# A change to a kernel

A Trainium2 kernel in raw Bass. Each change is traced through the code before it is run; then its result is given, and at the end why.

## The inputs

From the reference program:

~~~python
D_MODEL = 1024
BATCH = 1
SEQ = 512
DEPTH = 1
HEAD_DIM = 64
A_HEADS = 8
A_KV_HEADS = 2
A_WINDOW = 128
B_HEADS = 8
B_KV_GROUPS = 2
CMP_BLOCK = 32
CMP_STRIDE = 16
CMP_HIDDEN = 256
SLC_BLOCK = 64
SLC_TOPK = 16
NSA_WINDOW = 512
NUM_BUCKETS = 32
MAX_DISTANCE = 128
D_FF = 2816
CONV_WIDTH = 3
Q_BLOCK = 128
EPS = 1e-6
NEG = -1e30
BIG = 1e30
A_Q_DIM = A_HEADS * HEAD_DIM
A_KV_DIM = A_KV_HEADS * HEAD_DIM
B_Q_DIM = B_HEADS * HEAD_DIM
B_KV_DIM = B_KV_GROUPS * HEAD_DIM
B_GATE_DIM = 3 * B_HEADS
IN_SPLITS = (A_Q_DIM, A_KV_DIM, A_KV_DIM, B_Q_DIM, B_KV_DIM, B_KV_DIM, B_KV_DIM, B_KV_DIM, B_KV_DIM, B_KV_DIM, B_GATE_DIM, D_MODEL, D_MODEL)
IN_DIM = sum(IN_SPLITS)
IN_OFFSETS = tuple(int(o) for o in np.cumsum(IN_SPLITS)[:-1])
MEM_TOKENS = 256
ROPE_THETA = 10000.0
RMS_EPS = 1e-6
NEG_INF = -1e30
MLA_HEADS = 8
Q_LORA = 256
KV_LORA = 128
MLA_NOPE = 64
MLA_ROPE = 32
MLA_QK = MLA_NOPE + MLA_ROPE
MLA_V = 64
MLA_W = MLA_HEADS * MLA_V
DIFF_HEADS = 4
DIFF_D = 32
def setup_inputs(seed=0):
    out = dict(first_inputs(seed))
    for name, value in second_inputs(seed + 1).items():
        if name != "x":
            out[name + "_2"] = value
    return out
def setup_inputs(seed=0):
    import zlib
    import numpy as np
    out = dict(_drawn_inputs(seed))
    spreads = {}
    factors = {'norm_mix': 8.0,
     'attn_sinks': 8.0,
     'cmp_pos_k': 8.0,
     'norm_ffn': 3.42,
     'conv_b': 6.588,
     'norm_g_2': 8.0,
     'mla_q_norm_g_2': 8.0,
     'mla_kv_norm_g_2': 8.0,
     'mla_qn_g_2': 8.0,
     'mla_kn_g_2': 8.0,
     'diff_qn_g_2': 8.0,
     'diff_kn_g_2': 8.0,
     'diff_lambda_2': 3.683,
     'diff_subln_g_2': 8.0,
     'mem_norm_g_2': 8.0,
     'mem_qn_g_2': 8.0,
     'mem_kn_g_2': 8.0}
    for name, (base, spread) in spreads.items():
        noise = np.random.default_rng([zlib.crc32(name.encode()), seed]).standard_normal(out[name].shape)
        drawn = base * np.exp(spread * noise) if base else spread * noise
        out[name] = __import__('jax').numpy.asarray(drawn.astype(out[name].dtype))
    for name, factor in factors.items():
        out[name] = (out[name] * factor).astype(out[name].dtype)
    return out
~~~

## The kernel

This version passes the check below. Parts that the changes do not touch are left out, as marked.

~~~python
import math
import numpy as np
import concourse.bass as bass
from concourse import mybir
F = mybir.dt.float32
R = mybir.dt.float32r
I32 = mybir.dt.int32
ALU = mybir.AluOpType
ACT = mybir.ActivationFunctionType
AX = mybir.AxisListType
P = 128
SEQ = 512
NT = SEQ // P
D = 1024
KT = D // P
DH = 64
NH = 8
# ... lines 18 to 22 left out
NF = D_FF // P
# ... lines 24 to 29 left out
def fills(i):
    return FILL.get(i, []) + TAIL.get(i, [])
# ... lines 32 to 36 left out
         ("down", 12), ("mem", 4), ("down2", 12), ("tail", 25), ("wout2", 8)]
UNIT = {}
NU = 0
for _n, _c in _PLAN:
# ... lines 41 to 47 stand in the diff
    return UNIT["tail"] + TAIL_UNITS.index(name)
def gc_unit(kind, n):
    return UNIT["gc"] + GC.index((kind, n))
def ua_bank(n):
# ... lines 52 to 54 left out
COL = {}
# ... lines 56 to 75 left out
def build(nc, t, out):
    from contextlib import ExitStack
    ctx = ExitStack()
    with ctx:
# ... lines 80 to 83 left out
        with nc.sbuf_tensor("X", [P, KT, SEQ], F) as X:
            pass
        XR = sb("XR", [P, KT, SEQ], R)
        x_keep = nc.dram_tensor("x_keep", [P, KT, SEQ], F, kind="Internal").ap()
        with nc.sbuf_tensor("FX", [P, 8, SEQ], F) as FX:
# ... lines 89 to 91 left out
        with nc.sbuf_tensor("HF", [P, KT, SEQ], F) as HF:
            pass
        HHI = sb("HHI", [P, KT, SEQ], R)
        HLO = sb("HLO", [P, KT, SEQ], R)
        with nc.sbuf_tensor("BF", [P, 24, SEQ], F) as BF:
# ... lines 97 to 132 left out
        def hi(tile):
            return BHI[:, tile, :] if tile < 24 else HHI[:, tile - 24, :] if tile < 32 else XR[:, 2 * (tile - 32), :]
        def lo(tile):
            return BLO[:, tile, :] if tile < 24 else HLO[:, tile - 24, :] if tile < 32 else XR[:, 2 * (tile - 32) + 1, :]
        def part(w, tile):
            return (hi, lo)[w](tile)
# ... lines 139 to 142 left out
        def whole(tile, n=1):
# ... lines 144 to 153 left out
        split_hi, split_lo, unit_used = sem("split_hi"), sem("split_lo"), sem("unit_used")
        consts, dve_step, act_step = sem("consts"), sem("dve_step"), sem("act_step")
        n_sq, n_acc, n_tot, n_rin, n_rstd, n_hi, n_lo, scaled = [sem("norm_" + s) for s in
            ("sq", "acc", "tot", "rin", "rstd", "hi", "lo", "scaled")]
        SCALED = dict(proj=0, merge=11, ffn=19, z=19 + 2 * NF)
# ... lines 159 to 178 left out
        h_tok, h_sq, h_v, h_rin, h_rs, h_nrm, h_tr, h_hi, h_lo = [sem("head_" + s) for s in
# ... lines 180 to 182 left out
        stacked = [sem(f"stacked{h}") for h in range(4)]
        paired = [sem(f"paired{h}") for h in range(4)]
        diag = sem("diag")
        x_fin, x_out, x_in, m_tok = sem("x_fin"), sem("x_out"), sem("x_in"), sem("m_tok")
        ATT = {g: {s: sem(f"{g}_{s}") for s in
# ... lines 188 to 191 left out
        LATE_ORDER = [("mla", 0), ("mla", 1), ("diff", 0), ("mla", 2), ("mla", 3), ("diff", 1), ("mla", 4), ("diff", 2),
                      ("mla", 5), ("diff", 3), ("mla", 6), ("mem", 0), ("mem", 1), ("mem", 2), ("mem", 3), ("mla", 7)]
        CAUSAL = dict(spans=[(0, 128), (0, 256), (0, 384), (0, 512)], place=[(0, 0), (2, 0), (0, 128), (1, 0)],
                      groups=[[1], [0, 2], [3]])
# ... lines 196 to 202 left out
        KC = 0
# ... lines 204 to 219 left out
        ab = []
        heads = [(0, r, g) for r in range(4) for g in range(2)] + [(1, r, g) for r in range(4) for g in range(2)]
        for y, (blk, r, g) in enumerate(heads):
            rows = slice(g * DH, g * DH + DH)
            base = dict(qs=part(g, 4 * blk + r), y=y, rows=rows, ytile=4 * blk + r, bank=6 + y % 2, bias=y, h=4 * g + r, scale=DH ** -0.5)
            if blk == 0:
                ab.append(dict(base, kind="bias", ks=[part(w, K_AT[8][g]) for w in (0, 1)], v=[vtok(w, 0) for w in (0, 1)],
                               nkb=4, kb=window_kb, b0=[128, 0, 0, 0], sink=True, first=True, last=True, **WINDOW))
            else:
                for b, tile in ((1, 9), (2, 10)):
                    ab.append(dict(base, kind="bias", ks=[part(w, K_AT[tile][g]) for w in (0, 1)],
                                   v=[vtok(w, b) for w in (0, 1)], nkb=4, kb=causal_kb,
                                   b0=[384 - 128 * q_ for q_ in range(4)], gate=12 * g + 3 * r + b,
                                   first=b == 1, last=b == 2, **(WITH_CMP if b == 1 else CAUSAL)))
# ... lines 234 to 241 stand in the diff
                dv = whole(DV, 2).rearrange("p (t n) -> p t n", t=NT)
                dm.append(dict(kind="bias", h=h, stack=STACK[h][2 * m:2 * m + 2],
                               v=lambda kb, h=h, dv=dv: dv[:, kb, (h // 2) * P:(h // 2 + 1) * P],
                               nkb=4, kb=causal_kb, b0=[384 - 128 * q_ for q_ in range(4)], scale=32 ** -0.5,
                               y=h, rows=slice(64 * (h % 2), 64 * (h % 2) + 64), ytile=Y_DM + h // 2, ztile=4 + h // 2,
                               bank=6 + h % 2, first=m == 1, last=m == 1, mode=("hold", "sub")[m], diff=True, **CAUSAL))
        for h in range(4):
            rows = slice(64 * (h % 2), 64 * (h % 2) + 64)
            mv = whole(MV).rearrange("p (t n) -> p t n", t=2)
            dm.append(dict(kind="bias", b0=[0, 0, 0, 0], h=h, pair=(lo(24 + h), lo(28 + h)),
                           v=lambda kb, h=h, mv=mv: mv[:, kb, (h // 2) * P:(h // 2 + 1) * P],
                           nkb=2, kb=lambda kb: (0, SEQ), scale=64 ** -0.5, y=4 + h, rows=rows,
                           ytile=Y_MEM + h // 2, ztile=6 + h // 2, bank=6 + h % 2, first=True, last=True, **MEMORY))
        mla = []
        for h in range(NH):
            mla.append(dict(kind="bias", q=[part(w, LQ + h)[0:96] for w in (0, 1)],
                            k=[part(w, LK[h])[0:96] for w in (0, 1)],
# ... lines 259 to 262 left out
        LATE = [m for n, h in LATE_ORDER for m in (dm[2 * h:2 * h + 2] if n == "diff" else dm[8 + h:9 + h] if n == "mem" else [mla[h]])]
        for n, m in enumerate([m for m in LATE if m["last"]]):
            m["y"], m["bank"] = n, 6 + n % 2
        for maps in (ab, LATE):
            n = ng = nt = 0
            s_bank, t_bank = {}, {}
            for i, m in enumerate(maps):
                m["g0"], m["t0"] = ng, nt
                m["s_free"], m["t_free"] = [], []
                for g, qs in enumerate(m["groups"]):
                    b = m["place"][qs[0]][0]
                    m["s_free"].append(s_bank.get(b))
                    ng += 1
                    s_bank[b] = ("biased", ng)
                    if m.get("mode") != "hold":
                        m["t_free"].append(t_bank.get(b))
                        nt += 1
                        t_bank[b] = nt
# ... lines 281 to 287 stand in the diff
                m["n"] = n
                if maps is LATE and not m.get("diff"):
                    m["yf"] = 1 + len([n for n in maps[:i] if "yf" in n])
                at, m["p"] = 0, []
                for k0, nk in m["spans"]:
                    m["p"].append(at)
                    at += nk
        for m in LATE:
            m["pack"] = True
        GROUP = {"ab": (ab, PT_AB), "late": (LATE, PT_DM)}
        def diff_tile(maps, i):
# ... lines 299 to 309 stand in the diff
                return prob_cmp(m)[:, 32 * (q - 4):32 * (q - 3)]
            return prob(m)[:, m["p"][q]:m["p"][q] + m["spans"][q][1]]
        def prob_cmp(m):
            return YT[:, (m["i"] // 2 % 2) * P:(m["i"] // 2 % 2 + 1) * P]
# ... lines 314 to 333 left out
        def late(g, tiles, kpart, bank, tb):
# ... lines 335 to 346 left out
        SQUARES_OF = [n for n, h in enumerate(HEADS) if not h["mla"]]
# ... lines 348 to 363 left out
        PACK = HF[:, :, :].rearrange("p a b -> p (a b)")
# ... lines 365 to 368 left out
        def turned_aps(m, pt, q, w):
# ... lines 370 to 379 left out
            for k1, k2 in cuts:
                at = PACK[:, pt + packed(m, k1, q):pt + packed(m, k1, q) + P]
# ... lines 382 to 384 left out
        def turned_block(m, pt, kb, w):
# ... lines 386 to 388 left out
            at = pt + packed(m, kb, q0 // P)
# ... lines 390 to 403 left out
        def _(sp):
            sp.dma_start(RAW[:, 0, :], t["wstream"][0]).then_inc(raw_loaded[0], 16)
            sp.dma_start(TBL[0:NBUCKET, :], t["table"]).then_inc(ld_tbl, 16)
            sp.dma_start(FX[0:NBUCKET + 1, :, :].rearrange("p a b -> p (a b)")[:, 0:OH], t["onehot"]).then_inc(ld_oh, 16)
            sp.dma_start(RAW[:, 1, :], t["wstream"][1]).then_inc(raw_loaded[1], 16)
            sp.dma_start(RW[:, :], bass.AP(t["rows"].tensor, 0, [[0, P], [1, NROW]])).then_inc(ld_small, 16)
            sp.dma_start(POS[:, :], t["pos"]).then_inc(ld_small, 16)
            w = t["wstream"]
            for c in range(2, UNIT["wout"] + 1):
                sp.wait_ge(split_lo, c - 1)
# ... lines 414 to 432 left out
                sp.dma_start(dst, src).then_inc(raw_loaded[c % 2], 16)
            def stream_pairs(first, last, back):
                with sp.Fori(first, last) as i:
                    for s in range(2):
                        sp.wait_ge(split_lo, 2 * i + (s - 1))
                        sp.dma_start(RAW[:, s, :], t["wstream"][2 * i + (s - back)]).then_inc(raw_loaded[s], 16)
            def stream_one(c, at):
                sp.wait_ge(split_lo, c - 1)
                sp.dma_start(RAW[:, c % 2, :], w[at]).then_inc(raw_loaded[c % 2], 16)
            stream_pairs((UNIT["wout"] + 1) // 2, UNIT["mem"] // 2, 0)
            stream_one(UNIT["mem"] - 1, UNIT["mem"] - 1)
            for c in range(4):
# ... lines 445 to 472 stand in the diff
            for c in range(UNIT["tail"] // 2 * 2, NPOS):
                at = c - 4 if c < UNIT["tail"] else c - 2
                if UNIT["tail"] <= c < UNIT["wout2"]:
                    name = TAIL_UNITS[c - UNIT["tail"]]
# ... lines 477 to 482 stand in the diff
        @block.gpsimd
        def _(pool):
            pool.memset(IDN[:, :], 0.0)
            pool.memset(TRI[:, :], 0.0)
# ... lines 487 to 499 left out
            def low_half(i, s):
                pool.wait_ge(split_hi, 2 * i + (s + 1))
                pool.tensor_tensor(WLO[:, s, :], RAW[:, s, :], WHI[:, s, :].bitcast(F), ALU.subtract).then_inc(split_lo, 1)
# ... lines 503 to 511 left out
            def widest(name, m, done):
                pool.wait_ge(ATT[name]["normed"], m["n0"] + 1)
                ap = prob_of(m, 3)
                pool.tensor_scalar(ap, ap, stat(m, WT)[:, 3:4], None, ALU.mult).then_inc(done, 1)
            at = 2
            for i in range(8, len(ab)):
                ahead = UNIT["ua"] + 2 + len([n for n in UA_FILL if n + 1 < i and UA_FILL[n] % 2])
                if ahead > at:
                    low_halves(at, ahead)
                    at = ahead
# ... lines 522 to 525 left out
            for m in LATE:
# ... lines 527 to 536 left out
                elif "pair" in m:
                    pool.wait_ge(ATT["late"]["normed"], m["n0"] + 1)
# ... lines 539 to 544 left out
        def _(act):
            chain = Chain(act, act_step)
            def stream(c, n=0, i=0):
                if isinstance(c, int) and n == 0 and c >= NPOS:
                    return
                act.wait_ge(raw_loaded[c % 2], 16 * (c // 2 + 1) + 8 * n * i)
                if c >= 2 or n:
                    act.wait_ge(unit_used, (c - 1) + n * i)
                act.activation(WHI[:, c % 2, :], RAW[:, c % 2, :], ACT.Copy).then_inc(split_hi, 1)
            def used(c, n=0, i=0):
                act.wait_ge(unit_used, (c + 1) + n * i)
# ... lines 556 to 572 left out
            for j in range(4):
                act.dma_start(X[:, 2 * j:2 * j + 2, :], t["xT"][:, 2 * j:2 * j + 2, :]).then_inc(ld_x[j], 16)
            stream(0)
            act.wait_ge(ld_cols, 16)
            for kt in range(KT):
                if kt % 2 == 0:
                    act.wait_ge(ld_x[kt // 2], 16)
                act.activation(HHI[:, kt, :], X[:, kt, :], ACT.Copy, scale=col("g_mix", kt)).then_inc(n_hi, 1)
# ... lines 581 to 650 left out
            def gate_a(n):
                act.wait_ge(ga_done, n + 1)
                act.activation(X[:, n, :], X[:, n, :], ACT.Tanh, scale=0.5).then_inc(ga_sig, 1)
# ... lines 654 to 663 left out
            def attention(name):
                maps, pts = GROUP[name]
                A = ATT[name]
                for i in range(-1, len(maps) + (3 if name == "late" else 2)):
# ... lines 668 to 672 left out
                    if 0 <= i - 1 < len(maps) and maps[i - 1].get("mode") != "hold":
# ... lines 674 to 683 left out
                        for g, qs in enumerate(m["groups"]):
                            act.wait_ge(A["turned"], m["t0"] + g + 1)
# ... lines 686 to 699 left out
                    if name == "ab" and i == LATE_K:
                        act.wait_ge(A["scores"], ab[8]["g0"])
# ... lines 702 to 705 left out
                    if i + 1 < len(maps):
# ... lines 707 to 714 left out
                        if m.get("sink"):
# ... lines 716 to 718 left out
                        if name == "late" and i == -1:
                            act.wait_ge(lam_sum, 1)
                            act.activation(LAM[:, 2:4], LAM[:, 0:2], ACT.Exp).then_inc(lam_exp, 1)
                            used(tail("ukv"))
                            for tk in range(NT):
                                act.activation(whole(LV[tk]), PS[:, (4, 5, 6, 7)[tk], :], ACT.Copy).then_inc(vm_hi, 1)
# ... lines 725 to 734 stand in the diff
                        if "bias" in m and m["last"] and m["bias"] + 1 < 16 and m["bias"] >= 1:
                            act.wait_ge(A["biased"], m["g0"])
                            bias_load(m["bias"] + 1)
                    if name == "ab":
# ... lines 739 to 742 left out
                    if name == "ab" and UA_FILL.get(i - 1, 0) % 2:
# ... lines 744 to 746 left out
                    if tile is not None:
                        act.wait_ge(dm_y, tile + 1)
                        act.activation(hi(Y_DM + tile), YT, ACT.Copy).then_inc(dm_hi, 1)
                    if 0 <= i - 2 < len(maps) and maps[i - 2]["last"]:
                        m = maps[i - 2]
                        rows, yt = m["rows"], hi(m["ytile"])
                        act.wait_ge(A["pv"], m["n"])
                        if name == "ab":
                            act.activation(yt[rows, :], PS[rows, m["bank"], :], ACT.Copy).then_inc(A["y_hi"], 1)
                        elif m.get("diff"):
                            if m["h"] == 2:
                                act.wait_ge(dm_lo, 1)
                            act.activation(YT[rows, :], PS[rows, m["bank"], :], ACT.Copy).then_inc(A["y_hi"], 1)
# ... lines 760 to 762 left out
                        else:
                            act.wait_ge(A["y_f"], m["yf"])
                            act.activation(yt[rows, :], PS[rows, m["bank"], :], ACT.Copy).then_inc(A["y_hi"], 1)
            attention("ab")
            u = UNIT["merge"]
            for j in range(4):
                s = j % 2
                for e in range(2):
                    act.wait_ge(scaled, SCALED["merge"] + 2 * j + e + 1)
# ... lines 772 to 778 left out
                for e in range(2):
                    act.wait_ge(merge_dve, 6 * j + 3 + e)
                    act.activation(hi(14 + 2 * j + e), FX[:, 4 + 2 * e + s, :], ACT.Copy).then_inc(merge_act, 1)
                    act.dma_start(X[:, 2 * j + e, :], t["xT"][:, 2 * j + e, :]).then_inc(ld_xr, 16)
# ... lines 783 to 793 left out
            def ffn(i):
                for s in range(2):
                    pair = 2 * i + s
                    for e in range(2):
# ... lines 798 to 800 left out
                        act.wait_ge(scaled, 4 * i + (SCALED["ffn"] + 2 * s + e + 1))
                        if not isinstance(i, int):
                            act.wait_ge(ffn_dve, 12 * i + (6 * s - 12 + 5))
                        at = COL["conv"] + 4 * e + 8 * s
# ... lines 805 to 832 left out
            def square_free(k):
                at = SQUARES_OF.index(k)
# ... lines 835 to 909 left out
            for o in (0, 4):
                act.dma_start(x_keep[:, o:o + 4, :], X[:, o:o + 4, :]).then_inc(x_out, 16)
# ... lines 912 to 931 left out
            def silu(names):
                for z in names:
                    act.wait_ge(scaled, SCALED["z"] + 1 + ZS.index(z))
                    n = int(z[1])
                    act.activation(FX[:, n, :], FX[:, n, :], ACT.Silu).then_inc(z_done, 1)
            used(tail("u4"))
            mla_squares(2)
            head_root(2)
            used(tail("d3"))
# ... lines 941 to 946 left out
            stream(UNIT["tail"] + 12)
            stream(UNIT["tail"] + 13)
            used(tail("u5"))
            mla_squares(4)
# ... lines 951 to 961 stand in the diff
            head_root(5)
            head_hi(4)
            stream(UNIT["tail"] + 18)
            head_root(6)
# ... lines 966 to 968 left out
            used(tail("uk7"))
# ... lines 970 to 985 left out
            for n in range(KT):
                act.wait_ge(y_out, n + 1)
                act.dma_start(out[:, n, :], X[:, n, :]).then_inc(stored, 16)
            act.wait_ge(stored, 16 * KT)
        @block.vector
        def _(dve):
            chain = Chain(dve, dve_step)
            link = chain.link
            def norm_tile(k, i, s):
                dve.wait_ge(n_hi, 2 * i + (8 * k + s + 1))
                dve.scalar_tensor_tensor(out=tile_at(HLO, i, s), in0=tile_at(X, i, s), scalar=gain_at(NORM_GAIN[k], i, s),
                                         in1=tile_at(HHI, i, s).bitcast(F), op0=ALU.mult, op1=ALU.subtract).then_inc(n_lo, 1)
# ... lines 998 to 1007 left out
            def scale(bank):
                dve.tensor_tensor(PS[:, bank, :], PS[:, bank, :], RSTD, ALU.mult).then_inc(scaled, 1)
# ... lines 1010 to 1013 left out
            def weight_low(c):
# ... lines 1015 to 1017 left out
                dve.tensor_tensor(WLO[:, c % 2, :], RAW[:, c % 2, :], WHI[:, c % 2, :].bitcast(F), ALU.subtract).then_inc(split_lo, 1)
            weight_low(0)
            dve.wait_ge(ld_cols, 16)
            for kt in range(KT):
                dve.wait_ge(n_hi, kt + 1)
                dve.scalar_tensor_tensor(out=HLO[:, kt, :], in0=X[:, kt, :], scalar=col("g_mix", kt),
                                         in1=HHI[:, kt, :].bitcast(F), op0=ALU.mult, op1=ALU.subtract).then_inc(n_lo, 1)
# ... lines 1025 to 1041 left out
            for c in range(11):
                dve.wait_ge(unit_used, UNIT["proj"] + c + 1)
# ... lines 1044 to 1046 left out
                if c < 8:
                    low_from_psum(hi(c)[64:128, :], hi(c)[0:64, :], ps[0:64, :])
                    low_from_psum(lo(c)[0:64, :], lo(c)[64:128, :], ps[64:128, :]).then_inc(proj_out, 1)
                else:
                    for g in range(2 if c == 8 else 1):
                        rows = slice(64 * g, 64 * g + 64)
# ... lines 1053 to 1056 left out
            for c in (11, 12):
                dve.wait_ge(unit_used, UNIT["proj"] + c + 1)
# ... lines 1059 to 1063 left out
            def blocks(w):
                for g in range(2):
                    rows = slice(64 * g, 64 * g + 64)
# ... lines 1067 to 1077 left out
            def gate_a(n, c):
                dve.wait_ge(unit_used, c + 1)
                dve.tensor_tensor(X[:, n, :], PS[:, GA_BANK[n], :], RSTD, ALU.mult).then_inc(ga_done, 1)
# ... lines 1081 to 1085 left out
            for tk in range(NT):
                dve.wait_ge(v_hi, NT + 1)
                dve.scalar_tensor_tensor(out=vl[:, tk, :], in0=PS[:, 4 + tk, 0:384], scalar=RT[:, tk:tk + 1],
                                         in1=vh[:, tk, :].bitcast(F), op0=ALU.mult, op1=ALU.subtract).then_inc(v_lo, 1)
            blocks_low(1)
            dve.wait_ge(cb_built, 2)
            link(dve.memset(FX[:, 0, :], 0.0))
            gate_a(0, gc_unit("ga", 0))
# ... lines 1094 to 1101 stand in the diff
                    dve.wait_ge(ld_cmp, 16 * NH)
                if "bias" in m and m["first"]:
                    y = m["bias"]
                    dve.wait_ge(ld_bias[y % 2], 16 * (y // 2 + 1))
                for g, qs in enumerate(m["groups"]):
                    dve.wait_ge(A["scores"], m["g0"] + g + 1)
                    for q in qs:
                        (b, o), (_, nk) = m["place"][q], m["spans"][q]
                        init = NSINK[:, m["h"]:m["h"] + 1] if m.get("sink") else 3e38
# ... lines 1111 to 1113 left out
            def normed(A, m):
                pr = prob(m)
                dve.wait_ge(A["exped"], m["i"] + 1)
                if m.get("sink"):
# ... lines 1118 to 1135 left out
                for qs in m["groups"][:2] if "ks" in m or "latent" in m else m["groups"][:1] if "pair" in m else m["groups"]:
                    for q in qs:
# ... lines 1138 to 1144 left out
                        if m.get("mode") == "sub":
                            o = prob(m["prev"])[:, m["p"][q]:m["p"][q] + m["spans"][q][1]]
# ... lines 1147 to 1149 left out
                    ins.then_inc(A["normed"], 1)
            def attention(name):
                maps, pts = GROUP[name]
                A = ATT[name]
                for i in range(-1, len(maps) + (2 if name == "ab" else 3)):
                    steps = [(biased, i + 1), (normed, i)]
                    if name == "late" and i == 1:
# ... lines 1157 to 1163 stand in the diff
                        dve.wait_ge(cmp_hi, 1)
                        for g in range(2):
                            rows, kc = slice(64 * g, 64 * g + 64), slice(KC + 32 * g, KC + 32 * g + 32)
                            for half in (slice(0, 64), slice(64, 128)):
                                low_from_psum(lo(22)[half, kc], hi(22)[rows, kc], PS[rows, 2, 64 * g:64 * g + 32])
# ... lines 1169 to 1172 left out
                    if tile is not None:
# ... lines 1174 to 1179 left out
                    if 0 <= i - 3 < len(maps) and "yf" in maps[i - 3]:
                        m = maps[i - 3]
                        rows = m["rows"]
                        dve.wait_ge(A["y_hi"], m["y"] + 1)
                        low_from_psum(lo(m["ytile"])[rows, :], hi(m["ytile"])[rows, :], PS[rows, m["bank"], :]).then_inc(A["y_lo"], 1)
# ... lines 1185 to 1197 left out
                    if name == "ab" and i == LATE_K:
                        for ktile in (9, 10):
                            dve.wait_ge(late_hi, ktile - 8)
                            raw = key_raw(ktile)
                            rows = slice(64 * (ktile - 9), 64 * (ktile - 9) + 64)
# ... lines 1203 to 1206 left out
                    if name == "ab" and i - 1 in UA_FILL:
                        n = UA_FILL[i - 1]
                        if n % 2:
                            dve.wait_ge(unit_used, UNIT["ua"] + n // 2 + 1)
# ... lines 1211 to 1215 left out
                    if tile is not None:
                        dve.wait_ge(dm_hi, tile + 1)
                        low_from_psum(lo(Y_DM + tile), hi(Y_DM + tile), YT).then_inc(dm_lo, 1)
                    if 0 <= i - 2 < len(maps) and maps[i - 2]["last"]:
                        m = maps[i - 2]
                        rows, yh, yl = m["rows"], hi(m["ytile"]), lo(m["ytile"])
                        ps = PS[rows, m["bank"], :]
                        if name == "ab":
                            dve.wait_ge(A["y_hi"], m["y"] + 1)
                            low_from_psum(yl[rows, :], yh[rows, :], ps).then_inc(A["y_lo"], 1)
                        elif not m.get("diff"):
                            dve.wait_ge(A["pv"], m["n"])
                            dve.tensor_tensor(ps, ps, FX[rows, m["ztile"], :], ALU.mult).then_inc(A["y_f"], 1)
# ... lines 1229 to 1234 left out
            def rope_angles():
# ... lines 1236 to 1240 left out
                c1, c2, c3 = 6.28125, float(np.float32(2 * math.pi - 6.28125)), 0.0
                c3 = 2 * math.pi - c1 - c2
# ... lines 1243 to 1253 left out
            for j in range(4):
                s = j % 2
                for e in range(2):
                    dve.wait_ge(unit_used, UNIT["merge"] + 3 * j + e + 1)
# ... lines 1258 to 1264 left out
                dve.wait_ge(unit_used, UNIT["merge"] + 3 * j + 3)
# ... lines 1266 to 1296 left out
            def ffn(i):
                for s in range(2):
# ... lines 1299 to 1302 left out
                    for tap in (1, 0):
                        for e in range(2):
                            at = COL["conv"] + 4 * e + 8 * s
# ... lines 1306 to 1340 left out
            def head_norm(k):
# ... lines 1342 to 1346 left out
                at = 0
                groups = []
# ... lines 1349 to 1371 left out
            def head_turned(k):
# ... lines 1373 to 1376 left out
                at = sum(nt * g for _, g, _ in h["parts"])
# ... lines 1378 to 1404 left out
            def head_lo(k):
                h = HEADS[k]
                dve.wait_ge(h_hi, k + 1)
                for j, tile in enumerate(h["tiles"]):
# ... lines 1409 to 1412 left out
                    elif "gain_t" in h:
                        at = COL[h["gain_t"]]
# ... lines 1415 to 1418 left out
                ins.then_inc(h_lo, 1)
            def mla_norm(k):
# ... lines 1421 to 1423 left out
                dve.wait_ge(mla_sq, 1 + len([n for n in HEADS[:k] if n["mla"]]))
# ... lines 1425 to 1464 left out
            def z_scale(z, bank):
                if 4 <= z <= 6:
                    dve.wait_ge(h_tr, 5)
                if z == 7:
                    dve.wait_ge(r_out, 16)
                    dve.wait_ge(n_rstd, 4)
                dve.wait_ge(unit_used, tail(f"z{z}") + 1)
                dve.tensor_tensor(FX[:, z, :], PS[:, bank, :], RSTD, ALU.mult).then_inc(scaled, 1)
            for n, name in enumerate(("mkn", "mqn")):
                for half in range(2):
                    at = P * n + 64 * half
# ... lines 1476 to 1479 left out
            dve.tensor_reduce(mem_sums, FX[:, 4:8, :].rearrange("p a b -> p (a b)").rearrange("p (k n) -> p n k", k=KT),
                              AX.X, ALU.add).then_inc(mem_acc, 1)
# ... lines 1482 to 1521 left out
            mla_turned(4)
            head_lo(3)
            z_scale(7, 0)
# ... lines 1525 to 1533 stand in the diff
            mla_norm(7)
            mla_turned(7)
            z_scale(4, 1)
            head_lo(6)
            z_scale(3, 0)
            z_scale(6, 3)
# ... lines 1540 to 1542 left out
            dve.tensor_reduce(LAM[:, 0:2], prod, AX.X, ALU.add).then_inc(lam_sum, 1)
            head_lo(7)
            dve.wait_ge(h_tr, 8)
            biased(ATT["late"], LATE[0])
            z_scale(5, 3)
            attention("late")
# ... lines 1549 to 1551 left out
            dve.wait_ge(x_in, 32)
            dve.wait_ge(r_in, 16)
            x_final(0)
            for n in range(KT):
                dve.wait_ge(unit_used, UNIT["wout2"] + n + 1)
                dve.wait_ge(x_fin, n + 1)
                dve.tensor_tensor(X[:, n, :], PS[:, n % 2, :], X[:, n, :], ALU.add).then_inc(y_out, 1)
# ... lines 1559 to 1561 left out
        def _(pe):
# ... lines 1563 to 1571 left out
            def unit_T(c, bank, acts, n=0, i=0, subs=range(8), first=True, last=True, norm=None, tile_ready={}):
                arrive(c, n, i)
                subs = list(subs)
                for j in subs:
                    if j in tile_ready:
                        pe.wait_ge(*tile_ready[j])
                    if norm is not None:
                        pe.wait_ge(n_lo, 8 * norm + j + 1)
                    ins = three(PS[:, bank, :], weight(c, j), acts(j), first and j == subs[0], last and j == subs[-1])
                return ins
            H = lambda kt: (HHI[:, kt, :], HLO[:, kt, :])
# ... lines 1583 to 1590 left out
            for c in range(13):
                if c >= 4:
                    pe.wait_ge(proj_out, c - 3)
                unit_T(u + c, c % 4, H, norm=0 if c == 0 else None).then_inc(unit_used, 1)
# ... lines 1595 to 1607 left out
            def unit_tok(c, n, toks, acts, banks, first, last, kts=2, pitch=None, inc=True, free=None):
# ... lines 1609 to 1616 left out
                if inc:
                    ins.then_inc(unit_used, 1)
# ... lines 1619 to 1623 left out
            def gate_a(n):
                if n >= 2:
                    pe.wait_ge(ga_done, max(2, n))
                unit_T(gc_unit("ga", n), GA_BANK[n], H).then_inc(unit_used, 1)
            def compress(n):
# ... lines 1629 to 1636 left out
                ins.then_inc(unit_used, 1)
# ... lines 1638 to 1664 left out
            def scores(A, m):
# ... lines 1666 to 1831 left out
            def dense(name, acts, done, order, tile_ready):
                c0 = UNIT[name]
                unit_T(c0, 0, acts, subs=order, tile_ready=tile_ready).then_inc(unit_used, 1)
                unit_T(c0 + 1, 1, acts).then_inc(unit_used, 1)
                with pe.Fori(1, 4) as i:
                    for s in range(2):
                        pe.wait_ge(done, 2 * i + (s - 1))
                        unit_T(c0 + s, s, acts, 2, i).then_inc(unit_used, 1)
# ... lines 1840 to 1842 left out
            def ffn(i):
                for s in range(2):
                    if not isinstance(i, int):
                        pe.wait_ge(ffn_dve, 12 * i + (6 * s - 12 + 4))
                    for e in range(2):
                        first = isinstance(i, int) and s == 0 and e == 0
                        unit_T(u + 2 * s + e, 2 * e + s, H, 4, i, norm=1 if first else None).then_inc(unit_used, 1)
# ... lines 1850 to 1856 left out
            def head_turn(k):
                h = HEADS[k]
                pe.wait_ge(h_nrm, k + 1)
                if k:
                    pe.wait_ge(h_lo, k)
                for j, (o, w) in enumerate(h["turn"]):
                    for tk in range(h["nt"]):
                        dst = PS[0:w, 4, (2 * j + tk) * P:(2 * j + tk + 1) * P] if h.get("memk") \
                            else PS[0:w, 4 + j, tk * P:(tk + 1) * P]
                        ins = pe.transpose(dst, TOKENS[h["tb"]][:, tk * h["n"] + o:tk * h["n"] + o + w], IDN[:, :])
                ins.then_inc(h_tr, 1)
            def down(i, s):
# ... lines 1869 to 1871 left out
                for e in range(3):
                    if (i, s, e) == (0, 0, 2):
                        pe.wait_ge(ffn_dve, 6 * NF)
                    unit_T(base + 3 * s + e, s, lambda j, e=e: (hi(8 * e + j), lo(8 * e + j)), 0, 0,
                           range(min(8, NF - 8 * e)), e == 0, e == 2).then_inc(unit_used, 1)
# ... lines 1877 to 1897 left out
            def key_part(k, name):
# ... lines 1899 to 1903 left out
                ins.then_inc(unit_used, 1)
            def value_part():
# ... lines 1906 to 1910 left out
                ins.then_inc(unit_used, 1)
# ... lines 1912 to 1928 left out
            unit_tok(tail("d1"), 512, range(4), lambda c_, j: H(2 + j), 0, False, False)
            head_turn(1)
            unit_tok(tail("d2"), 512, range(4), lambda c_, j: H(4 + j), 0, False, False)
            pe.wait_ge(h_lo, 2)
            unit_tok(tail("u4"), 384, range(4), cq, 4, True, True)
            unit_tok(tail("d3"), 512, range(4), lambda c_, j: H(6 + j), 0, False, True)
            unit_tok(tail("m0"), 512, range(4), lambda c_, j: H(0 + j), 0, True, False, free=3)
            pe.wait_ge(*tok_at(2, 4))
            head_turn(2)
            unit_tok(tail("m1"), 512, range(4), lambda c_, j: H(2 + j), 0, False, False)
            unit_tok(tail("m2"), 512, range(4), lambda c_, j: H(4 + j), 0, False, False)
            pe.wait_ge(h_lo, 3)
            unit_tok(tail("u5"), 384, range(4), cq, 4, True, True)
            unit_tok(tail("m3"), 512, range(4), lambda c_, j: H(6 + j), 0, False, True)
            pe.wait_ge(*tok_at(5, 1))
            unit_T(tail("z7"), 0, H).then_inc(unit_used, 1)
# ... lines 1945 to 1960 stand in the diff
            unit_T(tail("z4"), 1, H).then_inc(unit_used, 1)
            unit_T(tail("z3"), 0, H).then_inc(unit_used, 1)
            pe.wait_ge(*tok_at(7, 4))
            unit_T(tail("z6"), 3, H).then_inc(unit_used, 1)
            head_turn(7)
            A = ATT["late"]
            pe.wait_ge(scaled, SCALED["z"] + 6)
            pe.wait_ge(h_lo, 7)
            scores(A, LATE[0])
            pe.wait_ge(scaled, SCALED["z"] + 7)
            unit_T(tail("z5"), 3, H).then_inc(unit_used, 1)
            pe.wait_ge(h_lo, 8)
            value_part()
            scores(A, LATE[1])
            pe.wait_ge(scaled, SCALED["z"] + 8)
            attention("late")
# ... lines 1977 to 2000 left out
def kernel(**inputs):
# ... lines 2002 to 2017 left out
    def pair(m, axis):
# ... lines 2019 to 2022 left out
    up = np.concatenate([tiles(pair(a["w_up_a"][0], 0)), tiles(pair(a["w_up_b"][0], 0))], axis=2)
# ... lines 2024 to 2034 left out
    ukv = a["w_ukv_2"][0].reshape(P, NH, 2, DH).transpose(0, 2, 1, 3).reshape(1, P, 1024)
    stream = np.concatenate([
        tiles(np.concatenate([pair(qa, 1), pair(qb, 1), ka, ksl, kw, kc, vc], axis=1)),
        pad(rows2(np.concatenate([va, vsl, vw, gn], axis=1), 408)), w1, merge, tiles(a["w_out"][0]), wf, down,
        pad(rows2(a["w_mem_kv_2"][0], 512)),
        pad(rows2(v[:, 0:416], 416)), pad(rows2(v[:, 416:928], 512)), pad(rows2(v[:, 928:1440], 512)),
        tiles(v[:, 1440:2464]), pad(uq), ukv, tiles(a["w_out_2"][0])])
# ... lines 2042 to 2052 left out
    rows = np.concatenate([a["mla_qn_g_2"][0], a["mla_kn_g_2"][0], a["diff_qn_g_2"][0], a["diff_kn_g_2"][0],
# ... lines 2054 to 2070 left out
~~~

## The check

Each version is built for the chip and then run in the instruction-level simulator with its race detector on. The run must end, and the outputs must be finite and agree with the reference within bounds. A version can fail by a data race, a semaphore race, a deadlock, NaN or inf, wrong values, a read of memory that it has not written, or a refusal by the build. The simulator fills memory that was never written with NaN and refuses most reads of bytes that still belong to an earlier tile.

## Change 1, to the kernel above

~~~diff
--- before.py
+++ after.py
@@ -41,7 +41,7 @@
     UNIT[_n] = NU
     NU += _c
 NPOS, NU = NU, NU - 2
-TAIL_UNITS = "c0 c1 c2 c3 d0 d1 d2 u4 d3 m0 m1 m2 u5 m3 z7 uk6 z0 z1 z2 uk7 z4 z3 z6 z5 ukv".split()
+TAIL_UNITS = "c0 c1 c2 c3 d0 d1 d2 u4 d3 m0 m1 m2 u5 m3 z7 z0 uk6 z1 z2 uk7 z4 z3 z6 z5 ukv".split()
 STORED = "c0 c1 c2 c3 d0 d1 d2 d3 m0 m1 m2 m3 z0 z1 z2 z3 z4 z5 z6 z7 u4 u5 ukv".split()
 ZS = [_u for _u in TAIL_UNITS if _u[0] == "z"]
 def tail(name):
@@ -234,8 +234,8 @@
                 ab[-2].update(cmp=12 * g + 3 * r, kcs=[part(w, 22)[:, KC + 32 * g:KC + 32 * g + 32] for w in (0, 1)])
         DQ, DK, DV, MQ, MK, MV, Y_DM, Y_MEM, PT_DM, CQ, CKV = 20, 8, 10, 12, 22, 23, 20, 12, (0, 1280), (16, 15), 14
         LQ, LK, LV, PT_L = 0, (34, 35, 17, 18, 32, 33, 19, 16), (29, 30, 15, 14), (0, 1280)
-        STACK = [[lo(24), lo(25), lo(26), lo(27)], [lo(28), lo(29), lo(30), lo(31)],
-                 [lo(10), lo(11), lo(23), hi(31)], [lo(14), lo(15), hi(17), lo(17)]]
+        STACK = [[lo(10), lo(11), lo(23), lo(15)], [lo(24), lo(25), lo(26), lo(27)],
+                 [lo(28), lo(29), lo(30), lo(31)], [lo(14), hi(31), hi(17), lo(17)]]
         dm = []
         for h in range(4):
             for m in range(2):
@@ -281,7 +281,8 @@
                 m["g1"], m["t1"] = ng, nt
                 m["n0"] = m["t0"] - max(0, i - 8) if maps is ab else m["t0"] - len([n for n in maps[:i] if "latent" in n or "pair" in n])
                 m["i"], m["prev"] = i, maps[i - 1]
-                m["slot"] = (i + 2) % 3 if maps is ab and i >= 9 else i % 2
+                m["slot"] = i % 3 if maps is LATE else (i + 2) % 3 if i >= 9 else i % 2
+                m["held"] = [n for n in maps[:i] if n["slot"] == m["slot"]][-1:]
                 m["prev2"] = max([n["t1"] for n in maps[:i] if n["slot"] == m["slot"]], default=0)
                 if m.get("mode") != "hold":
                     n += 1
@@ -299,11 +300,14 @@
             if 0 <= i < len(maps) and maps[i].get("diff") and maps[i]["last"] and maps[i]["h"] % 2:
                 return maps[i]["h"] // 2
             return None
+        LAST_THIRD = max(m["i"] for m in LATE if m["slot"] == 2)
         DIFF_AT = [m["i"] for m in LATE if m.get("diff") and m["last"] and m["h"] % 2]
         DIFF_BANK = [LATE[DIFF_AT[0]]["bank"], 5]
         def prob(m):
+            if m["slot"] == 2 and "latent" not in m and "diff" not in m and "pair" not in m:
+                return FX[:, 5:8, :].rearrange("p a b -> p (a b)")[:, 0:1280]
             if m["slot"] == 2:
-                return FX[:, 5:8, :].rearrange("p a b -> p (a b)")[:, 0:1280]
+                return X[:, 4:8, :].rearrange("p a b -> p (a b)")[:, 0:1280]
             return PB[:, m["slot"] * 1280:(m["slot"] + 1) * 1280]
         def prob_of(m, q):
             if q >= 4:
@@ -445,28 +449,32 @@
                 stream_one(UNIT["mem"] + c, UNIT["tail"] - 4 + c)
             stream_one(UNIT["down2"], UNIT["down2"] - 4)
             stream_pairs((UNIT["down2"] + 1) // 2, UNIT["tail"] // 2, 4)
+            def stack_part(h, m):
+                f = 64 * (h % 2) + 32 * m
+                rows = slice(f, f + 32)
+                for at in range(4):
+                    to = slice(32 * at, 32 * at + 32)
+                    sp.dma_start(STACK[h][2 * m][to, :].bitcast(F), part(at % 2, DQ + h // 2)[rows, :].bitcast(F)).then_inc(stacked[h], 16)
+                    sp.dma_start(STACK[h][2 * m + 1][to, :].bitcast(F), part(at // 2, DK + h // 2)[rows, :].bitcast(F)).then_inc(stacked[h], 16)
             def stack_heads():
-                sp.wait_ge(h_lo, 4)
                 sp.wait_ge(unit_used, UNIT["wout2"] - 1)
-                for h in range(4):
+                for h in range(1, 4):
                     if h == 3:
                         sp.wait_ge(unit_used, UNIT["wout2"])
                         sp.wait_ge(ATT["late"]["scores"], mla[2]["g1"])
                     for m in range(2):
-                        f = 64 * (h % 2) + 32 * m
-                        rows = slice(f, f + 32)
-                        for at in range(4):
-                            to = slice(32 * at, 32 * at + 32)
-                            sp.dma_start(STACK[h][2 * m][to, :].bitcast(F), part(at % 2, DQ + h // 2)[rows, :].bitcast(F)).then_inc(stacked[h], 16)
-                            sp.dma_start(STACK[h][2 * m + 1][to, :].bitcast(F), part(at // 2, DK + h // 2)[rows, :].bitcast(F)).then_inc(stacked[h], 16)
+                        stack_part(h, m)
             def pair_heads():
                 sp.wait_ge(h_lo, 8)
                 sp.wait_ge(ATT["late"]["scores"], dm[3]["g1"])
                 for h in range(4):
                     rows = slice(64 * (h % 2), 64 * (h % 2) + 64)
                     for w in range(2):
-                        to = slice(64 * w, 64 * w + 64)
-                        sp.dma_start(lo(24 + h)[to, :].bitcast(F), part(w, MQ + h // 2)[rows, :].bitcast(F)).then_inc(paired[h], 16)
+                        sp.dma_start(lo(24 + h)[64 * w:64 * w + 64, :].bitcast(F), part(w, MQ + h // 2)[rows, :].bitcast(F)).then_inc(paired[h], 16)
+                sp.wait_ge(ATT["late"]["scores"], dm[5]["g1"])
+                for h in range(4):
+                    rows = slice(64 * (h % 2), 64 * (h % 2) + 64)
+                    for w in range(2):
                         for half in (slice(0, 64), slice(64, 128)):
                             sp.dma_start(lo(28 + h)[half, 256 * w:256 * w + 256].bitcast(F),
                                          part(w, MK)[rows, 256 * (h // 2):256 * (h // 2) + 256].bitcast(F)).then_inc(paired[h], 16)
@@ -477,6 +485,10 @@
                     at = UNIT["tail"] + STORED.index("ukv" if name[:2] == "uk" else name)
                 sp.wait_ge(split_lo, c - 1)
                 sp.dma_start(RAW[:, c % 2, :], w[at]).then_inc(raw_loaded[c % 2], 16)
+                if c in (tail("z4"), tail("z3")):
+                    sp.wait_ge(h_lo, 4)
+                    sp.wait_ge(unit_used, tail("u5") + 1)
+                    stack_part(0, (tail("z4"), tail("z3")).index(c))
                 if c == UNIT["wout2"] + 1:
                     stack_heads()
                     pair_heads()
@@ -725,10 +737,12 @@
                         if name == "late" and i == 1:
                             stream(UNIT["wout2"])
                             stream(UNIT["wout2"] + 1)
-                        if name == "late" and i in (mla[4]["i"], mla[6]["i"]):
+                        if name == "late" and i == mla[6]["i"]:
                             act.wait_ge(A["scores"], maps[i]["g0"])
-                            o = 4 if i == mla[4]["i"] else 0
-                            act.dma_start(X[:, o:o + 4, :], x_keep[:, o:o + 4, :]).then_inc(x_in, 16)
+                            act.dma_start(X[:, 0:4, :], x_keep[:, 0:4, :]).then_inc(x_in, 16)
+                        if name == "late" and i == LAST_THIRD + 1:
+                            act.wait_ge(A["turned"], maps[LAST_THIRD]["t1"])
+                            act.dma_start(X[:, 4:8, :], x_keep[:, 4:8, :]).then_inc(x_in, 16)
                         if name == "late" and i == DIFF_AT[1] + 5:
                             act.wait_ge(dm_lo, 2)
                             act.dma_start(YT, r_keep).then_inc(r_in, 16)
@@ -951,11 +965,11 @@
             stream(UNIT["tail"] + 14)
             used(tail("m3"))
             head_evac(5)
+            stream(UNIT["tail"] + 15)
             head_root(4)
-            stream(UNIT["tail"] + 15)
             head_square(5)
+            stream(UNIT["tail"] + 16)
             head_hi(3)
-            stream(UNIT["tail"] + 16)
             stream(UNIT["tail"] + 17)
             used(tail("uk6"))
             mla_squares(6)
@@ -1094,8 +1108,10 @@
             gate_a(1, gc_unit("ga", 1))
             def biased(A, m):
                 pr = prob(m)
-                if m["i"] and m["prev"].get("mode") == "sub":
-                    dve.wait_ge(A["normed"], m["prev"]["n0"] + len(m["prev"]["groups"]))
+                for old in m["held"]:
+                    if old.get("mode") == "hold":
+                        minus = LATE[old["i"] + 1]
+                        dve.wait_ge(A["normed"], minus["n0"] + len(minus["groups"]))
                 if m["prev2"]:
                     dve.wait_ge(A["turned"], m["prev2"])
                 if m.get("cmp") is not None and m["bias"] == 8:
@@ -1157,7 +1173,7 @@
                         dve.wait_ge(lam_exp, 1)
                         link(dve.tensor_tensor(LAM[:, 0:1], LAM[:, 3:4], LAM[:, 2:3], ALU.subtract))
                         link(dve.tensor_scalar(LAM[:, 0:1], LAM[:, 0:1], -LAM_INIT, None, ALU.add))
-                    for f, j in (steps[::-1] if name == "late" and i > 0 else steps):
+                    for f, j in steps:
                         if 0 <= j < len(maps) and (name == "ab" or f is normed or j > 0):
                             f(A, maps[j])
                     if name == "ab" and i == LAST_CMP + 3:
@@ -1525,9 +1541,9 @@
             head_norm(5)
             head_turned(5)
             head_lo(4)
+            z_scale(0, 1)
             mla_norm(6)
-            z_scale(0, 1)
-            z_scale(1, 6)
+            z_scale(1, 0)
             mla_turned(6)
             head_lo(5)
             z_scale(2, 7)
@@ -1945,16 +1961,16 @@
             pe.wait_ge(*tok_at(4, 4))
             head_turn(3)
             pe.wait_ge(*tok_at(5, 4))
+            unit_T(tail("z0"), 1, H).then_inc(unit_used, 1)
             pe.wait_ge(h_lo, 2)
             key_part(6, "uk6")
-            unit_T(tail("z0"), 1, H).then_inc(unit_used, 1)
             head_turn(4)
+            pe.wait_ge(scaled, SCALED["z"] + 1)
+            unit_T(tail("z1"), 0, H).then_inc(unit_used, 1)
+            head_turn(5)
             pe.wait_ge(h_lo, 5)
-            unit_T(tail("z1"), 6, H).then_inc(unit_used, 1)
-            head_turn(5)
             unit_T(tail("z2"), 7, H).then_inc(unit_used, 1)
             pe.wait_ge(*tok_at(6, 4))
-            pe.wait_ge(h_lo, 2)
             key_part(7, "uk7")
             pe.wait_ge(scaled, SCALED["z"] + 4)
             head_turn(6)
~~~

### Trace

1. Hunks in order:
   - `TAIL_UNITS`: z0 moves before uk6.
   - `STACK`: heads 0 to 2 rotate, and head 3 takes hi(31) in place of lo(15).
   - `slot`: becomes i%3 for LATE, with a new `held`.
   - `LAST_THIRD` is new, and `prob` slot 2 for LATE is X[4:8].
   - SP: head 0 is stacked during the z4 and z3 loads, and the pair copies are split behind dm[3] and dm[5].
   - ACT: the X[4:8] reload moves to i == LAST_THIRD+1, and streams 15 and 16 move earlier.
   - DVE: `biased` waits through `held`, its step order changes, and z_scale(0,1) and z_scale(1,0) change place or bank.
   - PE: z0 in bank 1 precedes uk6, z1 goes to bank 0, and the waits move.

2. Unit order. TAIL_UNITS gives z7=14, z0=15, uk6=16, z1=17, z2=18, uk7=19, z4=20, z3=21, z6=22, z5=23, ukv=24. PE issues z7, z0, uk6, z1, z2, uk7, z4, z3, z6, z5, ukv, so each `unit_used` count meets the right unit. SP picks the source by name through STORED, so the weights follow. ZS stays z7 z0 z1 z2 z4 z3 z6 z5, and DVE scales in that order.

3. ACT streams, checked for a cycle.
   - stream(15) needs unit 13 (m3) used; `used(tail("m3"))` stands just before it.
   - stream(16) needs z7 used. PE runs z7 after `tok_at(5, 1)`, and head_evac(5) is already issued.
   - stream(17) needs z0 used. PE reaches z0 after head_turn(3) and `tok_at(5, 4)`; neither depends on anything ACT issues after stream(17).
   - stream(18) needs uk6 used, which `used(tail("uk6"))` already covers.
   
   No cycle appears.

4. PSUM banks. Does uk6 overwrite z0 in bank 1 before its scale? The body of key_part is left out. The earlier code put z0 in bank 1 straight after key_part(6), with no wait for uk6's evacuation, so uk6's tokens cannot lie in bank 1. z0 itself needs bank 1 free of head 5's tokens, and `pe.wait_ge(*tok_at(5, 4))` is just above it. z1 in bank 0 follows z7 there, and `pe.wait_ge(scaled, SCALED["z"] + 1)` means z7 is scaled. z2 in bank 7 comes after `h_lo, 5`, so head 4's turn banks 4 to 7 are read. z4 in bank 1 and z3 in bank 0 follow scaled +4, which covers z0 and z1. The bank arguments of z_scale(0,1), z_scale(1,0) and z_scale(2,7) match.

5. DVE order: head_lo(4), z_scale(0,1), mla_norm(6), z_scale(1,0). z_scale(0) waits for unit 15, which PE issues without needing head_lo(4). z_scale(1) waits for unit 17, behind head_turn(4) (h_nrm 5, h_lo 4) and z7's scale, all earlier on DVE. FX tiles 0 and 1 are the same destinations. Closed on the printed lines.

6. Early stacking of head 0. At c=20 SP has issued the z4 load, then waits `h_lo, 4` and `unit_used, tail("u5") + 1`. Head 3 is the diff q/k head (after d3), so h_lo 4 covers DQ and DK. ACT runs head_hi(3) before stream(17), so no later load is needed for it. Targets are lo(10), lo(11), lo(23) and lo(15). lo(15) is the low part of CQ tile 15, last read by u5. lo(10), lo(11) and lo(23) were already stack targets beside DV in 10-11 and MV in 23, so those `whole` tiles do not use them. An earlier user among the left-out tail lines cannot be checked.

7. Other stacks. Head 1 in lo(24..27) and head 2 in lo(28..31) overwrite HLO after `unit_used, wout2 - 1`, that is, through z5, the last reader of H. Head 3: lo(14) waits for ukv, tile 17 waits for mla[2] scores. hi(31) is HHI tile 7; PACK takes 2560 columns, tiles 0 to 4, and LV takes hi(29) and hi(30). No overlap. Pairs: lo(24+h) waits for dm[3], head 1's last map; lo(28+h) waits for dm[5], head 2's last. `paired[h]` still gets 6 increments of 16.

8. LATE indices: 0 mla0, 1 mla1, 2-3 diff0, 4 mla2, 5 mla3, 6-7 diff1, 8 mla4, 9-10 diff2, 11 mla5, 12-13 diff3, 14 mla6, 15-18 mem, 19 mla7. Slot 2 holds 2, 5, 8, 11, 14, 17. X shares bytes with XR, and LK[0]=34, LK[1]=35 are XR[4:8]: the keys of maps 0 and 1. Does biased(2) destroy them? It waits for map 2's score count. PE issues those after the scores of 0 and 1, and the Trainium skill's TensorE page says matmuls complete in program order. LK[4] and LK[5] lie in X[0:4], which the 1280 columns from tile 4 do not reach.

9. Slot reuse. Holds are 2, 6, 9, 12. Map 5 waits for normed of 3; 9 for 7; 12 for 10; 15 for 13. Each is an earlier DVE iteration: biased(5) runs at i=4, normed(3) at i=3. Other reuse waits `prev2`, e.g. biased(8) waits for turned of map 5, normed at i=5, while DVE stands at i=7. The last, biased(19) in slot 1, waits for map 16. biased(i+1) before normed(i) therefore needs nothing from normed(i).

10. Could biased(4), now before normed(3), overwrite statistics of map 2 that are still to be read? `stat` is left out. If it is indexed by slot, 4 uses slot 1 and 2 uses slot 2; a two-way parity index would collide. The ab loop already runs three slots through the same functions. The index cannot be read, so nothing is established.

11. X reload. LAST_THIRD=17, so ACT at i=18 waits for turned of map 17, which the i-1 branch of that same iteration already waits for. The block lies inside i+1 < 20, true at 19. Pool and DVE writes to that slot precede those transposes. x_in gets 16+16, and DVE waits for 32. The X[0:4] reload is as before.

12. New operands: `prob` on X is fp32 SBUF, like FX, and 1280 of 2048 columns fit. The mla key "latent", inferred from `n0`, steers `prob`; FX[5:8] keeps z5 to z7 safe.

13. No printed line gives a failure. The riskiest access is the slot-2 write over the keys of mla0 and mla1, closed by the map 2 score wait. Left open are the indexing of `stat` and unseen users of lo(10), lo(11) and lo(23). The forecast is a pass.

Verdict before the run: it passes the check (chance of passing: 73 in 100).

### Result

The version passed the check. It also gave the right result on a Trainium2 chip.

## Why change 1 passed

A near version failed with a data race:

~~~text
RaceCondition: Single-core race (core 0)
WRITE(HLO) without proper synchronization with prior op WRITE(HLO) that updates stacked2 to 16, but this WRITE only waited on stacked2 >= 0. Both are SDMA packets (numbered per (queue, engine) ring, over the whole run, in the order their producers registered them): prior is packets on HWDGE queue of SP (qSPDynamicHW) engines 0,1,2,3,4,5,6,7,8,9,10,11,12,13,14,15 (#192 on engine 0); current is packets on HWDGE queue of SP (qSPDynamicHW) engines 0,1,2,3,4,5,6,7,8,9,10,11,12,13,14,15 (#225 on engine 0): same ring (engine 0), but no packet from #192 up to (not including) #225 carries DMB or WB, an [cut]
[cut]
~~~

From that version to this one:

~~~diff
--- before.py
+++ after.py
@@ -471,6 +471,9 @@
                     rows = slice(64 * (h % 2), 64 * (h % 2) + 64)
                     for w in range(2):
-                        to = slice(64 * w, 64 * w + 64)
-                        sp.dma_start(lo(24 + h)[to, :].bitcast(F), part(w, MQ + h // 2)[rows, :].bitcast(F)).then_inc(paired[h], 16)
+                        sp.dma_start(lo(24 + h)[64 * w:64 * w + 64, :].bitcast(F), part(w, MQ + h // 2)[rows, :].bitcast(F)).then_inc(paired[h], 16)
+                sp.wait_ge(ATT["late"]["scores"], dm[5]["g1"])
+                for h in range(4):
+                    rows = slice(64 * (h % 2), 64 * (h % 2) + 64)
+                    for w in range(2):
                         for half in (slice(0, 64), slice(64, 128)):
                             sp.dma_start(lo(28 + h)[half, 256 * w:256 * w + 256].bitcast(F),
~~~

The change moves head 2's stack into `lo(28), lo(29), lo(30), lo(31)`, where head 1's stood before. These are HLO tiles 4 to 7, which `pair_heads` later overwrites with the MK copies. Head 2's maps are dm[4] and dm[5], at LATE indices 9 and 10. The older wait `sp.wait_ge(ATT["late"]["scores"], dm[3]["g1"])` covers only up to LATE index 7, head 1's last map. That still suffices for `lo(24 + h)`, now head 1's stack.

The line that keeps it right is `sp.wait_ge(ATT["late"]["scores"], dm[5]["g1"])`, before the second loop. Head 2's scores have then read the stack. PE's own wait on `stacked[2]` is in left-out lines, but the passing race check fits it.

The near version lacked this wait and the split of the loop. Its message names two HLO writes from SP's HWDGE queue. The prior one updates `stacked2`, and the current one had waited only on `stacked2 >= 0`. The current write is likely the first `lo(28 + h)` copy. Both packets use the same ring, and that gives no order: the Trainium skill's DMA page says two DMAs through one engine are not ordered, and the completion semaphore is the ordering a kernel author has. That rule decides the case, and the message applies it.

The trace in hindsight. The forecast was right. Step 7 decided it: it pairs `lo(28+h)` with dm[5], "head 2's last", which is the wait whose absence failed. The trace then named the slot-2 write over the mla0 and mla1 keys as the riskiest access. That risk is closed too, by the map 2 score wait. Step 4 inferred uk6's banks from the old order, step 6 took head 3 as the diff q/k head with HEADS left out, and step 10 left the `stat` index open. The pass shows no fault on the simulated run from `stat` or from other users of lo(10), lo(11) and lo(23), without showing the left-out lines. The chip result was also right.

To carry over. When a change rotates which buffers hold which head's data, recheck each later DMA that overwrites those buffers: where matmuls read the new occupant, as here, the engine that issues the DMA must be ordered behind the last of them, here by its wait on the scores; a shared DMA ring does not order one write after another.
